# A change to a kernel

A Trainium2 kernel in raw Bass. Each change is traced through the code before it is run; then its result is given, and at the end why.

## The inputs

From the reference program:

~~~python
D_MODEL = 2048
BATCH = 1
SEQ = 256
DEPTH = 1
N_META = 16
CHUNK = 64
NORM_EPS = 1e-6
NEG_BIG = -1e30
F_FLOOR = 1e-12
BRANCH_WIDTH = 1024
N_BRANCH = 3
A_HEADS = 8
A_DK = 128
A_DV = BRANCH_WIDTH // A_HEADS
B_HEADS = 4
B_DQK = 128
B_DV = BRANCH_WIDTH // B_HEADS
B_CONV = 4
C_HEADS = 16
C_DH = BRANCH_WIDTH // C_HEADS
C_DECAY_RANK = 64
C_ICLR_RANK = 64
C_LN_EPS = 64e-5
SPLITS = (
    A_HEADS * A_DK, A_HEADS * A_DK, BRANCH_WIDTH, BRANCH_WIDTH,
    B_HEADS * B_DQK, B_HEADS * B_DQK, BRANCH_WIDTH, BRANCH_WIDTH,
    B_HEADS, B_HEADS, BRANCH_WIDTH,
    BRANCH_WIDTH, BRANCH_WIDTH, BRANCH_WIDTH, C_DECAY_RANK, C_ICLR_RANK,
    BRANCH_WIDTH,
    D_MODEL, D_MODEL, D_MODEL,
)
N_IN = sum(SPLITS)
C_SHIFT_WIDTH = 3 * BRANCH_WIDTH + C_DECAY_RANK + C_ICLR_RANK
_first_inputs = first_inputs
_narrow_inputs = first_inputs
DEPTH_2 = 2
D_MIX = 2 * D_MODEL
EPS = 1e-6
POOL_WIDTH = D_MIX // 4
POOL_WINDOWS = (2, 4, 8, 16)
POOL_GROUP = POOL_WIDTH // 4
def setup_inputs(seed=0):
    out = dict(first_inputs(seed))
    for name, value in second_inputs(seed + 1).items():
        if name != "x":
            out[name + "_2"] = value
    return out
def setup_inputs(seed=0):
    import zlib
    import numpy as np
    out = dict(_drawn_inputs(seed))
    spreads = {}
    factors = {'meta_tokens_2': 8.0,
     'pre_norm_w_2': 6.095,
     'post_norm_w_2': 8.0,
     'pool_scale_2': 8.0,
     'conv_b_2': 64.0,
     'dt_bias_2': 4.188,
     'a_log_2': 15.417,
     'd_skip_2': 64.0,
     'ssd_norm_w_2': 64.0}
    for name, (base, spread) in spreads.items():
        noise = np.random.default_rng([zlib.crc32(name.encode()), seed]).standard_normal(out[name].shape)
        drawn = base * np.exp(spread * noise) if base else spread * noise
        out[name] = jnp.asarray(drawn.astype(out[name].dtype))
    for name, factor in factors.items():
        out[name] = (out[name] * factor).astype(out[name].dtype)
    return out
~~~

## The kernel

This version passes the check below. Parts that the changes do not touch are left out, as marked.

~~~python
from contextlib import ExitStack
import numpy as np
import concourse.bass as bass
from concourse import mybir
ALU = mybir.AluOpType
ACT = mybir.ActivationFunctionType
F32 = mybir.dt.float32
U8 = mybir.dt.uint8
AX_X = mybir.AxisListType.X
P = 128
D = 2048
KT = D // P
SEQ, META = 256, 16
T = SEQ + META
TT = [(0, 128), (128, 128), (256, 16)]
W8 = 8
SLOTS = 4
BLK = 256
# ... lines 19 to 28 left out
G_COL = CZ_COL + 1024
LEVELS = [1, 2, 4, 8, 16, 32, 64]
C = 64
# ... lines 32 to 64 left out
DT2_COL, Q2_COL, K2_COL, AG2_COL, IK2_COL = 7168, 7200, 8224, 8736, 10784
# ... lines 66 to 70 left out
def vector_columns(stacks):
    at = {}
    for g, stack in enumerate(stacks):
        row = 0
        for name, n in stack:
            at[name] = g * P + row
            row += n
    return at
# ... lines 79 to 85 stand in the diff
    for d in (128, 64):
        rot = d // 4
# ... lines 88 to 103 left out
class Turn:
    def __init__(self):
        self.n = 0
    def go(self, k=1):
        self.n += k
        return self.n
    def now(self, more=0):
        return self.n + more
# ... lines 112 to 115 left out
def build(nc, ins, out):
# ... lines 117 to 119 left out
    with ctx:
# ... lines 121 to 125 left out
        xnT = sb("xnT", [P, KT, T])
        merged = sb("merged", [P, KT, T])
        ring = sb("ring", [P, SLOTS, KT, BLK])
        G = sb("G", [P, 7, W8, T])
        tok = sb("tok", [P, 3072])
        wk = sb("wk", [P, 8, T])
        fc = sb("fc", [P, FCW])
        lev8 = sb("lev8", [P, (1 + len(LEVELS)) * P], U8)
        pv = sb("pv", [P, 2 * P])
        sm = sb("sm", [P, 384])
# ... lines 136 to 142 left out
        PVC = vector_columns(PV1)
# ... lines 144 to 147 left out
        bank = [ctx.enter_context(nc.psum_tensor(f"bank{i}", [P, 512], F32)) for i in range(8)]
        g = [G[:, i] for i in range(7)]
        def flat(a):
            return a.rearrange("p a t -> p (a t)")
        def real(a):
            return a[:, :, META:T]
        S = {name: sem(name) for name in NAMES}
        w_loaded = [S[f"w_loaded{s}"] for s in range(SLOTS)]
        proj_full, proj_free = S["proj_full"], S["proj_free"]
        br_full, br_free = S["br_full"], S["br_free"]
        work_full, work_free = S["work_full"], S["work_free"]
        turn_full, turn_free = S["turn_full"], S["turn_free"]
        count = {e: Counts() for e in ("sp", "pe", "act", "dve", "pool")}
        tiles = {e: count[e]["tiles"] for e in ("sp", "pe", "act", "dve")}
        work = {e: count[e]["work"] for e in ("pe", "dve")}
        work["act"] = Turn()
        turns = {e: count[e]["turns"] for e in ("pe", "act")}
        uses = {"pe": [count["pe"][f"slot{s}"] for s in range(SLOTS)]}
# ... lines 166 to 168 left out
        gain_rows, first_row = hT[0:KT, 2, 0:P], flat(wk)[:, 1408:1408 + T]
# ... lines 170 to 174 left out
        def wbank(n):
            return bank[2 + (n - 1) % 4]
        def tbank(n):
            return bank[6 + (n - 1) % 2]
        last_use = [None] * SLOTS
        def slot_load(sp, s, src, k=KT, width=BLK):
            if last_use[s]:
                sp.wait_ge(*last_use[s])
            elif s == 0:
                q = k // 4
                sp.dma_start(ring[:, s, 0:q], src[:, 0:q]).then_inc(S["w_q0"], 16)
                sp.dma_start(ring[:, s, q:2 * q], src[:, q:2 * q]).then_inc(S["w_q1"], 16)
                for i in range(2):
                    sp.dma_start(x_tok[i][:, D // 2:D], x[0, i * P:(i + 1) * P, D // 2:D]).then_inc(S[f"x{i}_in"], 16)
                sp.dma_start(ring[:, s, 2 * q:3 * q], src[:, 2 * q:3 * q]).then_inc(S["w_q2"], 16)
                sp.dma_start(ring[:, s, 3 * q:k], src[:, 3 * q:k]).then_inc(w_loaded[s], 16)
                return
            sp.dma_start(ring[:, s, 0:k, 0:width], src).then_inc(w_loaded[s], 16)
        def section_load(sp, w, col, n):
            wv = w.rearrange("(k p) n -> p k n", p=P)
            t0 = tiles["sp"].go(8 * n) - 8 * n
# ... lines 196 to 207 left out
            last_use[1] = (proj_full, tiles["sp"].go(n))
        def section_pe(pe, n, rhs, first=0):
# ... lines 210 to 220 left out
        def raw_section_pe(pe, step, second=None):
            for t in range(8):
                s, j = t // 2, t % 2
                if j == 0 and (t or not second):
                    pe.wait_ge(w_loaded[s], 16 * uses["pe"][s].go())
# ... lines 226 to 228 left out
                for k in range(KT):
                    if t == 0:
                        step(k)
                    if t == 2:
                        pe.wait_ge(S["xn_ready"], count["pe"]["xn_ready"].go())
# ... lines 234 to 244 stand in the diff
            v.wait_ge(proj_full, t0 + 1)
            out(0).then_inc(proj_free, 1)
            v.wait_ge(proj_full, t0 + 2)
            for k in range(8):
                normalise(k)
            out(1).then_inc(proj_free, 1)
            v.drain()
            v.nop().then_inc(S["seam_out"], 1)
            for k in range(8, KT):
                normalise(k)
        def section_act(act, n, dst, function=ACT.Copy, scale=1.0, first=0):
            t0 = tiles["act"].go(8 * n) - 8 * n
            with act.Fori(0, n) as i:
                for j in range(8):
# ... lines 259 to 264 stand in the diff
        def norm_bank(act):
            u = norm_uses[count["act"]["norms"].go() - 1]
            act.wait_ge(work_full, u)
            return wbank(u)
        def rms_root_act(act, first=0):
            row = sm[:, first:T]
            act.preload_act_table(ACT.Ln)
            act.activation(row, norm_bank(act)[:, first:T], ACT.Ln, bias=eps[:, 0:1]).then_inc(work_free, 1)
            act.drain()
            act.activation(row, row, ACT.Exp, scale=-0.5).then_inc(S["rms_rstd"], 1)
# ... lines 275 to 319 left out
        def merge_dve(v, b):
            v.wait_ge(proj_free, tiles["dve"].go(KT) + 2)
            with v.Fori(0, KT // 4) as i:
                for j in range(4):
                    gate, dst = hT[:, bass.ds(i * 4 + j, 1), META:T], merged[:, bass.ds(i * 4 + j, 1), META:T]
# ... lines 325 to 337 left out
        def sums_pe(pe, src, n, weights, per=1, first=0):
# ... lines 339 to 495 left out
            v.tensor_tensor(lt, raw, raw, ALU.subtract).then_inc(S["lb_in"], 1)
# ... lines 497 to 838 left out
        first = flat(hT[:, 4:KT])
# ... lines 840 to 1032 left out
            def wait():
                act.wait_ge(S["rk_in"], rk["act"]["in"].go())
# ... lines 1035 to 1104 left out
            def to(name):
                v.drain()
                v.nop().then_inc(S[name], 1)
# ... lines 1108 to 1374 left out
        def block_end_dve(v):
            tiles["dve"].go(KT)
            def accumulate(t):
                v.wait_ge(S["rms_sq"], count["dve"]["rms_sq"].go())
                sq, own, both = squares1[:, t, META:T], acc_own[:, META:T], acc_both[:, META:T]
# ... lines 1380 to 1409 left out
            v.tensor_scalar(c, wbank(work["dve"].n)[:, META:T], EPS, None, ALU.add).then_inc(work_free, 1)
# ... lines 1411 to 1415 left out
            v.tensor_tensor(n, wbank(work["dve"].n)[:, META:T], n, ALU.mult).then_inc(work_free, 1)
            v.drain()
            v.nop().then_inc(S["rows_in"], 1)
            v.wait_ge(S["rms_rstd"], rstd.go())
            v.tensor_tensor(c, n, l_row[:, META:T], ALU.add)
# ... lines 1421 to 1427 stand in the diff
            v.drain()
# ... lines 1429 to 1434 left out
        PVC2 = vector_columns(PV2)
        y_pool, rest = merged[:, 0:8], merged[:, 8:16]
        pool_w = flat(wk)[:, 0:2048].rearrange("p (k n) -> p k n", n=256)
        rows = rest[0:32]
        DT, ZZ, TM, DA = 0, 1, 2, 3
        cs_two = sb("cs", [P, 3, T])
        cs = cs_two[0:32]
        SSD_AT = [0, 272, 416]
        L_END = 432
        PARTS = [(0, 16), (16, 144), (144, T)]
        COLS = [(0, 0), (0, 1), (0, 2), (1, 1), (1, 2), (2, 2)]
        cols2 = sm[:, 0:288].rearrange("p (a h) -> p a h", h=32)
        bias2, alog2 = sm[0:32, 320:321], sm[0:32, 321:322]
# ... lines 1448 to 1455 left out
        exps = tok[:, 0:W8 * T].rearrange("p (a t) -> p a t", t=T)
# ... lines 1457 to 1467 left out
        q_, iq_, kv_ = g[1], g[0], g[6]
        attn, a_gate = g[2], rest
        kv_k, kv_i, iw_row = kv_[:, 0:2], kv_[:, 4:5], cs_two[32:48, 1, :]
        ROPE_TILES = [(q_, j, "A") for j in range(8)] + [(iq_, j, "I") for j in range(8)] + \
                     [(kv_k, 0, "A"), (kv_k, 1, "A"), (kv_i, 0, "I")]
# ... lines 1473 to 1478 stand in the diff
        def begin(layer):
            return META if layer == LAST else 0
        def vec2(name, n, at=0):
            return pv[:, PVC2[name] + at:PVC2[name] + at + n]
# ... lines 1483 to 1490 left out
        def layers_load(sp):
            for layer in range(LAYERS):
                for s in range(SLOTS):
                    last_use[s] = (proj_full, tiles["sp"].now(2 * s + 2 - 8))
                def cols(c, n):
                    return w2_rows[:, bass.ds(layer * KT, KT), c:c + n]
                def section(c0, n):
                    t0 = tiles["sp"].go(8 * n) - 8 * n
                    for s in range(SLOTS):
                        slot_load(sp, s, cols(c0 + s * BLK, BLK))
                    if n > 1:
                        with sp.Fori(0, n - 1) as i:
                            for s in range(SLOTS):
                                sp.wait_ge(proj_full, i * 8 + (t0 + 2 * s + 2))
                                sp.dma_start(ring[:, s], w2_rows[:, bass.ds(layer * KT, KT),
                                                                 bass.ds(i * (SLOTS * BLK) + (c0 + (SLOTS + s) * BLK), BLK)])\
# ... lines 1507 to 1520 stand in the diff
                    slot_load(sp, s, cols(K2_COL + s * BLK, BLK))
                    last_use[s] = (proj_full, tiles["sp"].go(2))
                sp.wait_ge(*last_use[2])
                for at in (0, 64):
                    sp.dma_start(ring[:, 2, :, at:at + 64], cols(IK2_COL, 64)).then_inc(w_loaded[2], 16)
                last_use[2] = (proj_full, tiles["sp"].go(2))
                t0 = tiles["sp"].go(16) - 16
# ... lines 1528 to 1547 left out
                tiles["sp"].go(16)
        def layers_pool(pool):
            pool.dma_start(meta2, ins["meta_tokens_2"]).then_inc(S["meta2_in"], 16)
            pool.dma_start(tables, ins["rope"]).then_inc(S["rope_in"], 16)
            for layer in range(LAYERS):
# ... lines 1553 to 1572 left out
                for i, (t0, n) in enumerate(TQ):
                    if i > 0:
                        pool.wait_ge(S["score_ready"], c["score_ready"].go())
                        sc = scratch[0][:, 0:t0 + n]
                        pool.affine_select(out=sc, in_=sc, compare_op=ALU.is_ge, fill=-1e30, base=t0,
                                           pattern=[[-1, t0 + n]], channel_multiplier=1).then_inc(S["score_masked"], 1)
                    pool.wait_ge(S["top_ready"], c["top_ready"].go())
                    kp = keep[0:n, i, 0:t0 + n]
                    pool.affine_select(out=kp, in_=kp, compare_op=ALU.is_ge, fill=-1e30, base=t0,
                                       pattern=[[-1, t0 + n]], channel_multiplier=1).then_inc(S["keep_ready"], 1)
        def layers_pe(pe):
            def use():
                pe.wait_ge(work_free, work["pe"].go())
                return wbank(work["pe"].n)
            def turn():
                pe.wait_ge(turn_free, turns["pe"].go())
# ... lines 1589 to 1603 stand in the diff
                return mm
            def tile(s, c, m, first=0):
                pe.wait_ge(proj_free, tiles["pe"].go())
                b = bank[(tiles["pe"].n - 1) % 2]
                project(b[0:m, first:T], s, c, m, first).then_inc(proj_full, 1)
            def loaded(s, parts=1):
                pe.wait_ge(w_loaded[s], 16 * uses["pe"][s].go(parts))
            for layer in range(LAYERS):
                m0 = begin(layer)
                if layer:
                    b = use()
                    norm_uses.append(work["pe"].n)
                    def step(k):
# ... lines 1617 to 1619 left out
                            mm.then_inc(work_full, 1)
# ... lines 1621 to 1631 stand in the diff
                    b = use()
                    for k in range(2):
# ... lines 1634 to 1641 stand in the diff
                    pe.transpose(b[0:n, 32 * i:32 * (i + 1)], rows[:, DT, t0:t0 + n], eye[0:32, 0:32])
                for a, (i, part) in enumerate(COLS):
                    t0, n = TT[i]
                    mm = pe.transpose(b[0:n, 32 * (3 + a):32 * (4 + a)], cs[:, part, t0:t0 + n], eye[0:32, 0:32])
                mm.then_inc(work_full, 1)
                def group_sums(gr):
                    b = use()
                    wait("sq_sum")
                    pe.matmul(b[:, m0:T], ones, G[:, 2 + gr // 2, 4 * (gr % 2), m0:T], start=True, stop=True).then_inc(work_full, 1)
# ... lines 1651 to 1792 left out
            for k in range(KT):
                wait("out_tile")
                q, jj = k // 4, k % 4
# ... lines 1796 to 1802 left out
        def layers_act(act):
            def wait(name, k=1):
                act.wait_ge(S[name], count["act"][name].go(k))
# ... lines 1806 to 1808 left out
            def section(n, dst, first=0):
                t0 = tiles["act"].go(8 * n) - 8 * n
                with act.Fori(0, n) as i:
                    for j in range(8):
                        act.wait_ge(proj_full, i * 8 + (t0 + (j + 1)))
                        act.activation(dst[:, bass.ds(i * 8 + j, 1), first:T], bank[j % 2][:, first:T].unsqueeze(1), ACT.Copy)\
                           .then_inc(proj_free, 1)
            def tile(dst, m, first=0):
                act.wait_ge(proj_full, tiles["act"].go())
                act.activation(dst[:, first:T], bank[(tiles["act"].n - 1) % 2][0:m, first:T], ACT.Copy)\
                   .then_inc(proj_free, 1)
# ... lines 1820 to 1822 left out
            for layer in range(LAYERS):
                m0 = begin(layer)
                if layer:
                    pre = vec2("pre_norm_w_2", 16)
                    for k in range(KT):
                        wait("h_tile")
                        act.activation(squares[:, k, :], hT[:, k, :], ACT.Square, scale=SQ).then_inc(S["rms_sq"], 1)
                        act.activation(xnT[:, k, :], hT[:, k, :], ACT.Copy, scale=pre[:, k:k + 1]).then_inc(S["raw_in"], 1)
                    rms_root_act(act)
# ... lines 1832 to 1870 stand in the diff
                            b = turned()
                            act.activation(tok3[0:n, i, 512 * q:512 * q + 512], b[0:n, :], ACT.Copy).then_inc(turn_free, 1)
                    done()
                    for pair in range(8):
                        wait("b2_in")
                        for hh, d in enumerate(decay):
                            h = 16 * half + 2 * pair + hh
                            for a, n, at, p0, p1 in decay_pieces(m0):
                                act.activation(d[0:n, at:at + p1 - p0], steps_at[hh][0:n, p0:p1], ACT.Relu,
                                               bias=cols2[0:n, 3 + a, h:h + 1], scale=-1.0)
# ... lines 1881 to 1885 left out
                        wait("sq_in")
# ... lines 1887 to 1949 left out
        def layers_dve(v):
            def wait(name, k=1):
                v.wait_ge(S[name], count["dve"][name].go(k))
# ... lines 1953 to 1955 left out
            def to(name):
                v.drain()
                v.nop().then_inc(S[name], 1)
# ... lines 1959 to 1964 left out
            def in_g(n):
                v.wait_ge(proj_free, tiles["dve"].go(n) + 2)
            ones_row = ones[:, 0:1]
            for layer in range(LAYERS):
# ... lines 1969 to 1971 left out
                if layer:
# ... lines 1973 to 2083 stand in the diff
                    r0 = 0 if dst is kv_k or dst is kv_i else m0
                    live, half, cos, sin = (slice(0, 32), 16, cosA, sinA) if kind == "A" else (slice(0, 96), 8, cosI, sinI)
                    t, d = partner[live, r0:T], dst[live, j, r0:T]
# ... lines 2087 to 2103 left out
                v.nop().then_inc(S["b2_pe"], 1)
                if layer == 0:
                    wait("rope_in", 16)
# ... lines 2107 to 2109 left out
                v.tensor_copy(cols2[0:16, 8, :], bb[0:16, 8, :])
                v.tensor_copy(cols2[:, 0:2, :], bb[:, 0:2, :])
# ... lines 2112 to 2118 stand in the diff
                        xt = tok3[0:n, i, :].rearrange("p (h d) -> p h d", d=64)
                        v.tensor_tensor(xt, xt, cols2[0:n, i, 16 * half:16 * half + 16].unsqueeze(2).to_broadcast([n, 16, 64]),
                                        ALU.mult)
                    to("b2_pe")
                    for gr in range(2 * half, 2 * half + 2):
# ... lines 2124 to 2130 left out
                        for pair in range(4):
                            for hh in range(2):
                                d = decay[hh]
                                wait("b2_act")
# ... lines 2135 to 2259 left out
            last_use[1] = (proj_full, tiles["sp"].go(2))
# ... lines 2261 to 2269 left out
            t0 = tiles["sp"].go(16) - 16
# ... lines 2271 to 2417 left out
        def _(v):
# ... lines 2419 to 2424 left out
            for k in range(KT):
                v.wait_ge(turn_full, k + 1)
                v.tensor_scalar(xnT[:, k, :], tbank(k + 1)[:, 0:T], gain[:, k:k + 1], None, ALU.mult).then_inc(turn_free, 1)
# ... lines 2428 to 2432 left out
            v.drain()
            v.nop().then_inc(S["diag_ready"], 1)
# ... lines 2435 to 2441 stand in the diff
            v.wait_ge(S["levels_in"], 16)
            v.tensor_copy(lev8[:], flat(wk)[:, 0:8 * P])
# ... lines 2444 to 2476 left out
~~~

## The check

Each version is built for the chip and then run in the instruction-level simulator with its race detector on. The run must end, and the outputs must be finite and agree with the reference within bounds. A version can fail by a data race, a semaphore race, a deadlock, NaN or inf, wrong values, a read of memory that it has not written, or a refusal by the build. The simulator fills memory that was never written with NaN and refuses most reads of bytes that still belong to an earlier tile.

## Change 1, to the kernel above

~~~diff
--- before.py
+++ after.py
@@ -79,7 +79,7 @@
 NAMES = [f"w_loaded{s}" for s in range(SLOTS)] + """
 proj_full proj_free br_full br_free work_full work_free turn_full turn_free heads_done merge_done meta_sq meta_h
 const_in stack_in stack_zero w_q0 w_q1 w_q2 x0_half x1_half warm_in gain_in gain_turned gain_ready row_full x0_in x1_in m_in eye_in levels_in x_sq x_rstd diag_ready x_back bias_in vectors_turned vectors_ready rms_sq rms_acc rms_rstd rows_in xn_ready raw_in seam_out h_tile out_tile out_full out_last y_tile y_ready
-lb_in lb_exp tok_ready hg_exp hg_in hg_m ml_act ml_in ml_pe rk_act rk_in rk_pe rk_tok rk_free ups_in exp_in exp_used conv_in sq_in sq_done sq_sum meta2_in p2_in pw_in rope_in ssd_done act_pe score_ready score_masked top_ready keep_ready relu_ready relu_used b2_act b2_in b2_pe out_ready out_done
+lb_in lb_exp tok_ready hg_exp hg_in hg_m ml_act ml_in ml_pe rk_act rk_in rk_pe rk_tok rk_free ups_in exp_in exp_used conv_in conv_out sq_in sq_done sq_sum meta2_in p2_in pw_in rope_in ssd_done act_pe score_ready score_masked top_ready keep_ready relu_ready relu_used st_full st_act st_dve st_sum st_turned b2_act b2_in b2_pe out_ready out_done
 """.split()
 def rope_tables():
     out = []
@@ -234,11 +234,11 @@
                     mm = pe.matmul(bank[j][:, 0:T], ring[:, s, k, j * P:(j + 1) * P], xnT[:, k, :],
                                    start=(k == 0), stop=(k == KT - 1))
                 mm.then_inc(proj_full, 1)
-        def raw_tiles_dve(v, row, m0):
+        def raw_tiles_dve(v, row, m0, into):
             def out(j):
                 if m0:
-                    v.tensor_copy(g[0][:, j, 0:m0], bank[j][:, 0:m0])
-                return v.tensor_tensor(g[0][:, j, m0:T], bank[j][:, m0:T], row, ALU.mult)
+                    v.tensor_copy(into[:, j, 0:m0], bank[j][:, 0:m0])
+                return v.tensor_tensor(into[:, j, m0:T], bank[j][:, m0:T], row, ALU.mult)
             def normalise(k):
                 v.tensor_tensor(xnT[:, k, m0:T], xnT[:, k, m0:T], row, ALU.mult).then_inc(S["xn_ready"], 1)
             t0 = tiles["dve"].now()
@@ -259,6 +259,97 @@
                     act.wait_ge(proj_full, i * 8 + (t0 + j + 1))
                     act.activation(dst[:, bass.ds(i * 8 + j, 1), first:T], bank[j % 2][:, first:T].unsqueeze(1), function,
                                    scale=scale).then_inc(proj_free, 1)
+        HALF = KT // 2
+        MID = META + P
+        units = {e: Turn() for e in ("pe", "act", "dve")}
+        unit_slots = []
+        sum_space = ring[:, SLOTS - 1].rearrange("p k c -> p (k c)")
+        sums = [sum_space[:, 1024 * i:1024 * (i + 1)].rearrange("p (k c) -> p k c", c=P) for i in range(3)]
+        def quarters(s):
+            w = ring[:, s]
+            return w[:, 0:HALF, 0:P], w[:, HALF:KT, 0:P], w[:, 0:HALF, P:2 * P], w[:, HALF:KT, P:2 * P]
+        def unit_pe(pe, s, lo, x12, x22, x21, x11, skip=0):
+            n = units["pe"].go() - 1
+            t = tiles["pe"].go(1 + skip) - skip
+            own, other = bank[(t - 1) % 2], bank[t % 2]
+            u = uses["pe"][s].go()
+            unit_slots.append((s, u))
+            a11, a12, a21_less, a22 = quarters(s)
+            s1, s2, s4 = sums
+            def product(out_, weights, x, start):
+                for k in range(HALF):
+                    mm = pe.matmul(out_, weights[:, k, :], x(k), start=(start and k == 0), stop=(k == HALF - 1),
+                                   skip_group_check=True)
+                return mm
+            pe.wait_ge(w_loaded[s], 16 * u)
+            pe.wait_ge(proj_free, t)
+            if n:
+                pe.wait_ge(S["st_dve"], 3 * n)
+            product(own[:, lo:MID], a11, lambda k: xnT[:, k, lo:MID], True).then_inc(S["st_full"], 1)
+            pe.wait_ge(proj_free, t + 1)
+            product(other[:, lo:MID], a12, lambda k: xnT[:, HALF + k, lo:MID], True).then_inc(S["st_full"], 1)
+            pe.wait_ge(S["st_act"], 3 * n + 1)
+            pe.wait_ge(S["st_sum"], 4 * n + 2)
+            product(own[:, META:MID], s2, lambda k: x22[:, k, :], False).then_inc(S["st_full"], 1)
+            pe.wait_ge(S["st_dve"], 3 * n + 1)
+            product(other[:, MID:T], s1, lambda k: x12[:, k, :], True).then_inc(S["st_full"], 1)
+            pe.wait_ge(S["st_act"], 3 * n + 2)
+            pe.wait_ge(S["st_sum"], 4 * n + 3)
+            product(own[:, lo:MID], a21_less, lambda k: x21[:, k, lo:MID], False).then_inc(S["st_full"], 1)
+            pe.wait_ge(S["st_act"], 3 * n + 3)
+            pe.wait_ge(S["st_sum"], 4 * n + 4)
+            product(other[:, MID:T], s4, lambda k: xnT[:, HALF + k, MID:T], False).then_inc(S["st_full"], 1)
+            pe.wait_ge(S["st_dve"], 3 * n + 2)
+            product(own[:, lo:MID], a22, lambda k: x11[:, k, lo:MID], False).then_inc(proj_full, 1 + skip)
+        def unit_first_act(act, d1, lo):
+            n, own = units["act"].now(), bank[tiles["act"].now() % 2]
+            act.wait_ge(S["st_full"], 6 * n + 1)
+            act.activation(d1[:, lo:MID], own[:, lo:MID], ACT.Copy).then_inc(S["st_act"], 1)
+        def unit_middle_act(act, d1, d2):
+            n, own, other = units["act"].now(), bank[tiles["act"].now() % 2], bank[(tiles["act"].now() + 1) % 2]
+            act.wait_ge(S["st_full"], 6 * n + 3)
+            act.activation(d1[:, MID:T], own[:, META:MID], ACT.Copy).then_inc(S["st_act"], 1)
+            act.wait_ge(S["st_full"], 6 * n + 4)
+            act.activation(d2[:, MID:T], other[:, MID:T], ACT.Copy).then_inc(S["st_act"], 1)
+        def unit_last_act(act, d2, lo, skip=0):
+            own = bank[tiles["act"].now() % 2]
+            units["act"].go()
+            act.wait_ge(proj_full, tiles["act"].go(1 + skip))
+            act.activation(d2[:, lo:MID], own[:, lo:MID], ACT.Copy).then_inc(proj_free, 1 + skip)
+        def unit_sums12_dve(v, n, part):
+            s, u = unit_slots[n]
+            a11, a12, a21, a22 = quarters(s)
+            s1, s2, s4 = sums
+            if part == 0:
+                v.wait_ge(w_loaded[s], 16 * u)
+                if n:
+                    v.wait_ge(S["st_full"], 6 * (n - 1) + 4)
+                v.tensor_tensor(s1, a21, a22, ALU.add).then_inc(S["st_sum"], 1)
+                v.drain()
+            else:
+                v.tensor_tensor(s2, s1, a11, ALU.subtract).then_inc(S["st_sum"], 1)
+        def unit_sums34_dve(v, n):
+            s, u = unit_slots[n]
+            a11, a12, a21, a22 = quarters(s)
+            s1, s2, s4 = sums
+            v.tensor_tensor(a21, a11, a21, ALU.subtract).then_inc(S["st_sum"], 1)
+            v.drain()
+            if n:
+                v.wait_ge(S["st_full"], 6 * (n - 1) + 6)
+            v.tensor_tensor(s4, a12, s2, ALU.subtract).then_inc(S["st_sum"], 1)
+        def unit_ends_dve(v, d1, d2, lo, which):
+            n, own, other = units["dve"].now(), bank[tiles["dve"].now() % 2], bank[(tiles["dve"].now() + 1) % 2]
+            if which == 0:
+                v.wait_ge(S["st_full"], 6 * n + 2)
+                v.wait_ge(S["st_act"], 3 * n + 1)
+                v.tensor_tensor(d1[:, lo:MID], d1[:, lo:MID], other[:, lo:MID], ALU.add).then_inc(S["st_dve"], 1)
+            elif which == 1:
+                v.wait_ge(S["st_full"], 6 * n + 5)
+                v.wait_ge(S["st_act"], 3 * n + 3)
+                v.tensor_tensor(d2[:, MID:T], d2[:, MID:T], own[:, META:MID], ALU.add).then_inc(S["st_dve"], 1)
+            else:
+                v.wait_ge(S["st_full"], 6 * n + 6)
+                v.tensor_tensor(d1[:, MID:T], d1[:, MID:T], other[:, MID:T], ALU.add).then_inc(S["st_dve"], 1)
         SQ = float(D) ** -0.5
         WARM = 8
         norm_uses = []
@@ -1421,7 +1512,7 @@
             v.drain()
             v.nop().then_inc(S["rows_in"], 1)
             v.wait_ge(S["rms_rstd"], rstd.go())
-            raw_tiles_dve(v, c, META)
+            raw_tiles_dve(v, c, META, g[6])
             v.drain()
             for k in range(KT):
                 v.scalar_tensor_tensor(hT[:, k, META:T], hT[:, k, META:T], gf[:, k:k + 1], r1, ALU.mult, ALU.mult)
@@ -1473,6 +1564,27 @@
         EARLY = 2
         squares = G[:, 0:2].rearrange("p a b t -> p (a b) t")
         out_sb = [flat(G[:, 2 + i])[:, 0:D] for i in range(2)]
+        UNITS = 28
+        EXPS = 4
+        POOL_V = g[6]
+        x12 = flat(rest[:, 4:8])[:, 0:8 * P].rearrange("p (k t) -> p k t", t=P)
+        x22 = flat(g[0])[:, 0:8 * P].rearrange("p (k t) -> p k t", t=P)
+        x21 = flat(g[0])[:, 8 * P:8 * P + 8 * MID].rearrange("p (k t) -> p k t", t=MID)
+        x11 = tok[:, EXPS * T:EXPS * T + 8 * MID].rearrange("p (k t) -> p k t", t=MID)
+        unit_cols = [1024 + BLK * u for u in range(12)] + [4096 + BLK * u for u in range(12)] + \
+                    [Q2_COL + BLK * u for u in range(4)]
+        def unit_slot(u):
+            return (u + 1) % 3
+        def unit_skip(u):
+            return 1 if u == 11 else 0
+        def unit_tile(t):
+            if t < 24:
+                return G[:, 1 + t // W8, t % W8, :]
+            if t < 48:
+                return G[:, 4 + (t - 24) // W8, t % W8, :]
+            return q_[:, t - 48, :]
+        def unit_from(u, m0):
+            return 0 if 12 <= u < 24 else m0
         LAST = LAYERS - 1
         gpost = sm[:, 354:370]
         out_banks = []
@@ -1507,14 +1619,16 @@
                                   .then_inc(w_loaded[s], 16)
                     for s in range(SLOTS):
                         last_use[s] = (proj_full, t0 + (8 * (n - 1) + 2 * s + 2))
-                section(0, 2)
-                section(2048, 2)
-                sp.wait_ge(*last_use[1])
+                section(0, 1)
+                sp.wait_ge(*last_use[0])
                 for at, c0, n in ((0, DT2_COL, 32), (32, IK2_COL + 64, 16)):
-                    sp.dma_start(ring[:, 1, :, at:at + n], cols(c0, n)).then_inc(w_loaded[1], 16)
-                last_use[1] = (proj_full, tiles["sp"].go(2))
-                section(4096, 3)
-                section(Q2_COL, 1)
+                    sp.dma_start(ring[:, 0, :, at:at + n], cols(c0, n)).then_inc(w_loaded[0], 16)
+                last_use[0] = (proj_full, tiles["sp"].go())
+                for u in range(UNITS):
+                    s = unit_slot(u)
+                    slot_load(sp, s, cols(unit_cols[u], BLK))
+                    last_use[s] = (proj_full, tiles["sp"].go(1 + unit_skip(u)))
+                last_use[SLOTS - 1] = (proj_full, tiles["sp"].now())
                 section(AG2_COL + 1024, 1)
                 section(AG2_COL, 1)
                 for s in range(2):
@@ -1589,15 +1703,6 @@
                 return tbank(turns["pe"].n)
             def wait(name, k=1):
                 pe.wait_ge(S[name], count["pe"][name].go(k))
-            def section(n, first=0):
-                at = [u.go(n) - n for u in uses["pe"]]
-                t0 = tiles["pe"].go(8 * n) - 8 * n
-                with pe.Fori(0, n) as i:
-                    for s in range(SLOTS):
-                        pe.wait_ge(w_loaded[s], i * 16 + (at[s] * 16 + 16))
-                        for j in range(2):
-                            pe.wait_ge(proj_free, i * 8 + (t0 + (2 * s + j + 1)))
-                            project(bank[j][:, first:T], s, j * P, P, first).then_inc(proj_full, 1)
             def project(out_, s, c, m, first=0):
                 for k in range(KT):
                     mm = pe.matmul(out_, ring[:, s, k, c:c + m], xnT[:, k, first:T], start=(k == 0), stop=(k == KT - 1))
@@ -1621,11 +1726,11 @@
                         wait("raw_in")
                     pe.wait_ge(proj_free, tiles["pe"].now(2))
                     raw_section_pe(pe, step)
-                section(1, m0)
-                section(2, m0)
-                loaded(1, 2)
-                pe.wait_ge(proj_free, tiles["pe"].go(2) - 1)
-                project(bank[0][0:48, 0:T], 1, 0, 48).then_inc(proj_full, 2)
+                loaded(0, 2)
+                tile(0, 0, 48)
+                wait("st_turned")
+                for u in range(12):
+                    unit_pe(pe, unit_slot(u), unit_from(u, m0), x12, x22, x21, x11, unit_skip(u))
                 wait("pw_in", 16)
                 wait("b2_pe")
                 for j in range(W8):
@@ -1634,8 +1739,8 @@
                         mm = pe.matmul(b[:, m0:T], pool_w[:, 2 * (j // 2) + k, (j % 2) * P:(j % 2 + 1) * P],
                                        y_pool[:, 2 * (j // 2) + k, m0:T], start=(k == 0), stop=(k == 1))
                     mm.then_inc(work_full, 1)
-                section(3)
-                section(1, m0)
+                for u in range(12, UNITS):
+                    unit_pe(pe, unit_slot(u), unit_from(u, m0), x12, x22, x21, x11, unit_skip(u))
                 wait("b2_pe")
                 b = use()
                 for i, (t0, n) in enumerate(TT):
@@ -1832,39 +1937,56 @@
                 tiles["act"].go(2)
                 wait("seam_out")
                 for j in range(2, W8):
-                    tile(g[0][:, j, :], P)
-                def exp_slot():
+                    tile(POOL_V[:, j, :], P)
+                def sigmoid_slot():
                     n = count["act"]["exp_used"].go() - 1
-                    if n >= W8:
-                        act.wait_ge(S["exp_used"], n - W8 + 1)
-                    return exps[:, n % W8, :]
-                def gate_tile(dst):
-                    act.wait_ge(proj_full, tiles["act"].go())
-                    b = bank[(tiles["act"].n - 1) % 2][:, m0:T]
-                    act.activation(dst[:, m0:T], b, ACT.Copy)
-                    act.activation(exp_slot()[:, m0:T], b, ACT.Exp, scale=-1.0).then_inc(proj_free, 1)
-                def conv_exp(t):
+                    if n >= EXPS:
+                        act.wait_ge(S["exp_used"], n - EXPS + 1)
+                    return exps[:, n % EXPS, :]
+                def gate_sigmoid(t):
+                    act.wait_ge(S["st_dve"], 3 * (UNITS * layer + t // 2) + 3)
+                    act.activation(sigmoid_slot()[:, m0:T], unit_tile(t)[:, m0:T], ACT.Sigmoid).then_inc(S["exp_in"], 1)
+                def conv_first(t):
+                    if t >= W8:
+                        act.wait_ge(S["exp_used"], 48 * layer + 24 + t - W8 + 1)
+                    act.wait_ge(S["st_dve"], 3 * (UNITS * layer + 12 + t // 2) + 3)
+                    cw, cbias = PVC2["conv_w_2"], PVC2["conv_b_2"]
+                    act.activation(wk[:, t % W8, :], unit_tile(24 + t), ACT.Identity, bias=pv[:, cbias + t:cbias + t + 1],
+                                   scale=pv[:, cw + 72 + t:cw + 73 + t]).then_inc(S["conv_out"], 1)
+                def conv_sigmoid(t):
                     wait("conv_in")
-                    act.activation(exp_slot(), wk[:, t % W8, :], ACT.Exp, scale=-1.0).then_inc(S["exp_in"], 1)
-                for j in range(3 * W8):
-                    gate_tile(G[:, 1 + j // W8, j % W8, :])
-                wait("b2_in")
-                act.wait_ge(proj_full, tiles["act"].go(2))
-                act.activation(rows[:, DT, :], bank[0][0:32, 0:T], ACT.Copy)
-                act.activation(iw_row, bank[0][32:48, 0:T], ACT.Copy).then_inc(proj_free, 2)
-                for t in range(3 * W8):
-                    tile(G[:, 4 + t // W8, t % W8, :], P)
-                    if t:
-                        conv_exp(t - 1)
-                    if t == 2:
+                    act.activation(sigmoid_slot(), wk[:, t % W8, :], ACT.Sigmoid).then_inc(S["exp_in"], 1)
+                def first_part(u):
+                    act.drain()
+                    if 1 <= u <= 12:
+                        gate_sigmoid(2 * u - 2)
+                    if 14 <= u <= 25:
+                        conv_sigmoid(2 * (u - 14) + 1)
+                    if 13 <= u <= 24:
+                        conv_first(2 * (u - 13))
+                        conv_first(2 * (u - 13) + 1)
+                def second_part(u):
+                    if 1 <= u <= 12:
+                        gate_sigmoid(2 * u - 1)
+                    if 13 <= u <= 24:
+                        conv_sigmoid(2 * (u - 13))
+                    if u == 2:
                         wait("b2_in")
                         act.activation(rows[:, ZZ, :], rows[:, ZZ, :], ACT.Exp)
                         act.activation(alog2, alog2, ACT.Exp)
                         done()
-                for j in range(W8):
-                    tile(q_[:, j, :], P, m0)
-                    if j == 0:
-                        conv_exp(3 * W8 - 1)
+                act.wait_ge(proj_full, tiles["act"].go())
+                act.activation(rows[:, DT, :], bank[0][0:32, 0:T], ACT.Copy)
+                act.activation(iw_row, bank[0][32:48, 0:T], ACT.Copy).then_inc(proj_free, 1)
+                for u in range(UNITS):
+                    d1, d2, lo = unit_tile(2 * u), unit_tile(2 * u + 1), unit_from(u, m0)
+                    if u == 12:
+                        wait("b2_in")
+                    unit_first_act(act, d1, lo)
+                    first_part(u)
+                    unit_middle_act(act, d1, d2)
+                    second_part(u)
+                    unit_last_act(act, d2, lo, unit_skip(u))
                 for half in range(2):
                     for i, (t0, n) in enumerate(TT):
                         for q in range(2):
@@ -1973,111 +2095,158 @@
                     work["dve"].go()
                     count["dve"]["rms_sq"].go(KT)
                     wait("rms_rstd")
-                    raw_tiles_dve(v, sm[:, 0:T], 0)
+                    raw_tiles_dve(v, sm[:, 0:T], 0, g[6])
                 for half in range(2):
                     v.tensor_copy(dskip[64 * half:64 * half + 64, :],
                                   skips[64 * half:64 * half + 64, :].rearrange("p (a two) -> p a two", two=2)[:, :, half])
                 v.drain()
-                for j in range(W8):
-                    in_g(1)
-                    v.tensor_tensor_scan(rest[:, j, :], ones_row.to_broadcast([P, T]), g[0][:, j, :], 0.0, ALU.mult, ALU.add)
+                b11, b21, b12, b22 = (xnT[:, 0:HALF, META:MID], xnT[:, HALF:KT, META:MID], xnT[:, 0:HALF, MID:T],
+                                      xnT[:, HALF:KT, MID:T])
+                v.tensor_tensor(x12, b12, b11, ALU.subtract)
+                v.tensor_tensor(x21[:, :, META:MID], b22, b12, ALU.subtract)
+                v.tensor_scalar(x21[:, :, 0:META], xnT[:, 0:HALF, 0:META], -1.0, None, ALU.mult)
+                v.tensor_tensor(x22, b22, x12, ALU.subtract)
+                v.tensor_copy(x11[:, :, 0:META], xnT[:, HALF:KT, 0:META])
+                v.drain()
+                v.tensor_tensor(x11[:, :, META:MID], b21, x22, ALU.subtract)
+                to("st_turned")
+                base = tiles["dve"].go(W8 + 1) - W8 - 1
+                def pool(j):
+                    v.wait_ge(proj_free, base + j + 3)
+                    v.tensor_tensor_scan(g[5][:, j, :], ones_row.to_broadcast([P, T]), POOL_V[:, j, :], 0.0, ALU.mult, ALU.add)
                     v.drain()
                     if j % 2 == 0:
-                        continue
+                        return
                     i, w = j // 2, 2 << (j // 2)
-                    s2, y2, x2 = rest[:, 2 * i:2 * i + 2], y_pool[:, 2 * i:2 * i + 2], g[0][:, 2 * i:2 * i + 2]
+                    s2, y2, x2 = g[5][:, 2 * i:2 * i + 2], y_pool[:, 2 * i:2 * i + 2], POOL_V[:, 2 * i:2 * i + 2]
                     v.tensor_tensor(y2[:, :, w:T], s2[:, :, w:T], s2[:, :, 0:T - w], ALU.subtract)
                     v.tensor_tensor(y2[:, :, 0:w], s2[:, :, 0:w],
                                     const("inverse")[:, 0:w].unsqueeze(1).to_broadcast([P, 2, w]), ALU.mult)
                     v.drain()
                     v.scalar_tensor_tensor(y2[:, :, w:T], y2[:, :, w:T], 1.0 / w, x2[:, :, w:T], ALU.mult, ALU.subtract)
                     v.tensor_tensor(y2[:, :, 0:w], y2[:, :, 0:w], x2[:, :, 0:w], ALU.subtract)
-                to("b2_pe")
-                v.nop().then_inc(S["b2_in"], 1)
-                for j in range(3 * W8):
-                    in_g(1)
-                    z = G[:, 1 + j // W8, j % W8, m0:T]
-                    slot = exps[:, (count["dve"]["exp_used"].go() - 1) % W8, m0:T]
-                    v.tensor_scalar(slot, slot, 1.0, None, ALU.add)
-                    v.drain()
-                    v.reciprocal(slot, slot)
-                    v.drain()
+                def gate(t):
+                    wait("exp_in")
+                    slot = exps[:, (count["dve"]["exp_used"].go() - 1) % EXPS, m0:T]
+                    z = unit_tile(t)[:, m0:T]
                     v.tensor_tensor(z, z, slot, ALU.mult).then_inc(S["exp_used"], 1)
-                in_g(2)
                 def row(a):
                     return rows[:, a, :]
-                v.tensor_scalar(row(DT), row(DT), bias2, None, ALU.add)
-                v.drain()
-                v.scalar_tensor_tensor(row(ZZ), row(DT), -1.0, row(DT), ALU.mult, ALU.min)
-                to("b2_in")
-                for j in range(0, W8, 2):
-                    v.wait_ge(work_full, work["dve"].go(2))
-                    for jj in (j, j + 1):
-                        v.scalar_tensor_tensor(y_pool[:, jj, m0:T], wbank(work["dve"].n - 1 + jj - j)[:, m0:T],
-                                               vec2("pool_scale_2", 1, jj), g[1][:, jj, m0:T],
-                                               ALU.mult, ALU.mult).then_inc(work_free, 1)
-                v.drain()
-                def steps():
-                    wait("b2_act")
-                    v.tensor_scalar(row(TM), row(ZZ), 2.0, None, ALU.add)
-                    v.drain()
-                    v.reciprocal(row(TM), row(TM))
-                    v.drain()
-                    v.tensor_tensor(row(ZZ), row(ZZ), row(TM), ALU.mult)
-                    v.drain()
-                    v.tensor_tensor(row(TM), row(ZZ), row(ZZ), ALU.mult)
-                    v.drain()
-                    v.tensor_scalar(row(DA), row(TM), 1.0 / 17, 1.0 / 15, ALU.mult, ALU.add)
-                    v.drain()
-                    v.tensor_tensor(row(DA), row(DA), row(TM), ALU.mult)
-                    v.drain()
-                    for k in (13, 11, 9, 7, 5, 3):
-                        v.scalar_tensor_tensor(row(DA), row(DA), 1.0 / k, row(TM), ALU.add, ALU.mult)
+                def steps(part):
+                    if part == 0:
+                        v.tensor_scalar(row(DT), row(DT), bias2, None, ALU.add)
                         v.drain()
-                    v.scalar_tensor_tensor(row(DA), row(DA), 1.0, row(ZZ), ALU.add, ALU.mult)
-                    v.tensor_scalar(row(DT), row(DT), 0.0, None, ALU.max)
-                    v.drain()
-                    v.scalar_tensor_tensor(row(DT), row(DA), 2.0, row(DT), ALU.mult, ALU.add)
-                    v.drain()
-                    v.tensor_scalar(row(DA), row(DT), alog2, -1.0, ALU.mult, ALU.mult)
-                    v.drain()
-                    for t0, t1 in PARTS:
-                        v.tensor_tensor_scan(cs[:, 0, t0:t1], ones_row[0:32].to_broadcast([32, t1 - t0]),
-                                             rows[:, DA, t0:t1], 0.0, ALU.mult, ALU.add)
-                    v.drain()
-                    for q in range(1, 4):
-                        v.tensor_copy(cs_two[32 * q:32 * q + 32, 0, :], cs[:, 0, :])
-                    v.tensor_copy(cs[:, 1, 16:T], cs[:, 0, 16:T])
-                    v.tensor_copy(cs[:, 2, 144:T], cs[:, 0, 144:T])
-                    v.tensor_scalar(cs[:, 1, 0:16], cs[:, 0, 0:16], cs[:, 0, 15:16], None, ALU.subtract)
-                    v.drain()
-                    v.tensor_scalar(cs[:, 2, 0:144], cs[:, 1, 0:144], cs[:, 0, 143:144], None, ALU.subtract)
-                    v.drain()
-                cw, cbias = PVC2["conv_w_2"], PVC2["conv_b_2"]
+                        v.scalar_tensor_tensor(row(ZZ), row(DT), -1.0, row(DT), ALU.mult, ALU.min)
+                        to("b2_in")
+                    if part == 1:
+                        wait("b2_act")
+                        v.tensor_scalar(row(TM), row(ZZ), 2.0, None, ALU.add)
+                        v.drain()
+                        v.reciprocal(row(TM), row(TM))
+                        v.drain()
+                        v.tensor_tensor(row(ZZ), row(ZZ), row(TM), ALU.mult)
+                        v.drain()
+                    if part == 2:
+                        v.tensor_tensor(row(TM), row(ZZ), row(ZZ), ALU.mult)
+                        v.drain()
+                        v.tensor_scalar(row(DA), row(TM), 1.0 / 17, 1.0 / 15, ALU.mult, ALU.add)
+                        v.drain()
+                        v.tensor_tensor(row(DA), row(DA), row(TM), ALU.mult)
+                        v.drain()
+                    if part in (3, 4):
+                        for k in ((13, 11, 9) if part == 3 else (7, 5, 3)):
+                            v.scalar_tensor_tensor(row(DA), row(DA), 1.0 / k, row(TM), ALU.add, ALU.mult)
+                            v.drain()
+                    if part == 5:
+                        v.scalar_tensor_tensor(row(DA), row(DA), 1.0, row(ZZ), ALU.add, ALU.mult)
+                        v.tensor_scalar(row(DT), row(DT), 0.0, None, ALU.max)
+                        v.drain()
+                        v.scalar_tensor_tensor(row(DT), row(DA), 2.0, row(DT), ALU.mult, ALU.add)
+                        v.drain()
+                        v.tensor_scalar(row(DA), row(DT), alog2, -1.0, ALU.mult, ALU.mult)
+                        v.drain()
+                    if part == 6:
+                        for t0, t1 in PARTS:
+                            v.tensor_tensor_scan(cs[:, 0, t0:t1], ones_row[0:32].to_broadcast([32, t1 - t0]),
+                                                 rows[:, DA, t0:t1], 0.0, ALU.mult, ALU.add)
+                        v.drain()
+                    if part == 7:
+                        for q in range(1, 4):
+                            v.tensor_copy(cs_two[32 * q:32 * q + 32, 0, :], cs[:, 0, :])
+                        v.tensor_copy(cs[:, 1, 16:T], cs[:, 0, 16:T])
+                        v.tensor_copy(cs[:, 2, 144:T], cs[:, 0, 144:T])
+                    if part == 8:
+                        v.tensor_scalar(cs[:, 1, 0:16], cs[:, 0, 0:16], cs[:, 0, 15:16], None, ALU.subtract)
+                        v.drain()
+                        v.tensor_scalar(cs[:, 2, 0:144], cs[:, 1, 0:144], cs[:, 0, 143:144], None, ALU.subtract)
+                        v.drain()
+                cw = PVC2["conv_w_2"]
                 def conv(t):
-                    in_g(1)
-                    src, dst = G[:, 4 + t // W8, t % W8, :], wk[:, t % W8, :]
-                    v.tensor_scalar(dst, src, pv[:, cw + 72 + t:cw + 73 + t], pv[:, cbias + t:cbias + t + 1], ALU.mult, ALU.add)
+                    wait("conv_out")
+                    src, dst = unit_tile(24 + t), wk[:, t % W8, :]
                     for d in range(1, 4):
-                        v.drain()
                         at = cw + 24 * (3 - d) + t
                         v.scalar_tensor_tensor(dst[:, d:T], src[:, 0:T - d], pv[:, at:at + 1], dst[:, d:T], ALU.mult, ALU.add)
-                    to("conv_in")
+                        v.drain()
+                    v.nop().then_inc(S["conv_in"], 1)
                 def conv_silu(t):
                     wait("exp_in")
-                    slot = exps[:, (count["dve"]["exp_used"].go() - 1) % W8, :]
-                    v.tensor_scalar(slot, slot, 1.0, None, ALU.add)
-                    v.drain()
-                    v.reciprocal(slot, slot)
-                    v.drain()
-                    v.tensor_tensor(G[:, 4 + t // W8, t % W8, :], wk[:, t % W8, :], slot, ALU.mult).then_inc(S["exp_used"], 1)
-                for t in range(3 * W8):
-                    conv(t)
-                    if t:
-                        conv_silu(t - 1)
-                    if t == W8:
-                        steps()
-                conv_silu(3 * W8 - 1)
+                    slot = exps[:, (count["dve"]["exp_used"].go() - 1) % EXPS, :]
+                    v.tensor_tensor(unit_tile(24 + t), wk[:, t % W8, :], slot, ALU.mult).then_inc(S["exp_used"], 1)
+                def first_part(u):
+                    if u == 0:
+                        pool(W8 - 1)
+                        to("b2_pe")
+                    if u == 1:
+                        v.wait_ge(proj_free, base + W8 + 3)
+                        steps(0)
+                    if 2 <= u <= 13:
+                        gate(2 * u - 3)
+                    if 3 <= u <= 11:
+                        steps(u - 2)
+                    if 14 <= u <= 25:
+                        conv_silu(2 * (u - 14) + 1)
+                    if 13 <= u <= 24:
+                        conv(2 * (u - 13))
+                def second_part(u):
+                    if 1 <= u <= 12:
+                        gate(2 * u - 2)
+                    if 13 <= u <= 24:
+                        conv(2 * (u - 13) + 1)
+                        conv_silu(2 * (u - 13))
+                def pool_ends():
+                    for j in range(0, W8, 2):
+                        v.wait_ge(work_full, work["dve"].go(2))
+                        for jj in (j, j + 1):
+                            v.scalar_tensor_tensor(y_pool[:, jj, m0:T], wbank(work["dve"].n - 1 + jj - j)[:, m0:T],
+                                                   vec2("pool_scale_2", 1, jj), g[1][:, jj, m0:T],
+                                                   ALU.mult, ALU.mult).then_inc(work_free, 1)
+                    to("b2_in")
+                n0 = UNITS * layer
+                for j in range(W8 - 1):
+                    pool(j)
+                v.wait_ge(proj_full, base + W8)
+                unit_sums12_dve(v, n0, 0)
+                unit_sums12_dve(v, n0, 1)
+                unit_sums34_dve(v, n0)
+                for u in range(UNITS):
+                    n, d1, d2, lo = n0 + u, unit_tile(2 * u), unit_tile(2 * u + 1), unit_from(u, m0)
+                    unit_ends_dve(v, d1, d2, lo, 0)
+                    first_part(u)
+                    if u + 1 < UNITS:
+                        unit_sums12_dve(v, n + 1, 0)
+                    unit_ends_dve(v, d1, d2, lo, 1)
+                    if u + 1 < UNITS:
+                        unit_sums12_dve(v, n + 1, 1)
+                    unit_ends_dve(v, d1, d2, lo, 2)
+                    units["dve"].go()
+                    tiles["dve"].go(1 + unit_skip(u))
+                    if u + 1 < UNITS:
+                        unit_sums34_dve(v, n + 1)
+                    second_part(u)
+                    if u == 11:
+                        pool_ends()
+                v.wait_ge(proj_free, tiles["dve"].now() + 2)
                 v.drain()
                 def rope(n):
                     dst, j, kind = ROPE_TILES[n]
@@ -2112,7 +2281,6 @@
                 v.tensor_copy(cols2[:, 3:8, :], bb[:, 3:8, :]).then_inc(work_free, 1)
                 v.drain()
                 spread_steps(0)
-                in_g(W8)
                 for half in range(2):
                     wait("b2_act")
                     for i, (t0, n) in enumerate(TT):
@@ -2435,7 +2603,7 @@
             v.wait_ge(S["row_full"], 1)
             v.tensor_copy(first_row, bank[5][:, 0:T])
             v.drain()
-            raw_tiles_dve(v, first_row, 0)
+            raw_tiles_dve(v, first_row, 0, g[0])
             v.drain()
             v.wait_ge(S["vectors_ready"], 1)
             v.wait_ge(S["const_in"], 16)
~~~

### Trace

1. Hunks in order.
 - NAMES gains `conv_out`, `st_full`, `st_act`, `st_dve`, `st_sum`, `st_turned`.
 - `raw_tiles_dve` takes a destination `into`.
 - New unit helpers replace two 128-column tiles by seven half-size products over `ring` slots and banks 0 and 1. `sums` lives in ring slot 3.
 - The block end writes raw tiles to `g[6]`.
 - New views: `x12` in `rest[:, 4:8]`, `x22` and `x21` in `g[0]`, `x11` in `tok`; also unit tables.
 - SP loads 28 units through slots 1, 2, 0.
 - PE loses `section` and gains units.
 - ACT uses Sigmoid and takes the first conv term.
 - DVE builds the x operands, the sums and the ends, and spreads pool, steps, gate and conv over the units.
 - `in_g(W8)` goes; the first block keeps `g[0]`.

2. Is the algebra right? S1=A21+A22, S2=S1-A11, A21 becomes A11-A21, S4=A12-S2. x12=B12-B11, x22=B22-x12, x21=B22-B12, x11=B21-x22.
 - own = A11·B11 + S2·x22 gives U2. Adding (A11-A21)·x21 gives U3, and A22·x11 gives C21.
 - d1 low = P1+P2. d1 high = U2+P5+S4·B22. d2 high = P5+U3. All four are the Winograd results.
 - Meta columns: x21 is -X1 and x11 is X2, so own = A11X1-(A11-A21)X1+A22X2 = A21X1+A22X2. Correct.

3. Do the accumulate bits hold? P1 starts on `own[:, lo:MID]`, setting bits of those columns; P6 on `META:MID` and P7 then add. P5 restarts `other` and clears the bank's bits, but by the Trainium skill's PSUM page no data. P2 there has also been read: `pe.wait_ge(S["st_dve"], 3 * n + 1)` precedes P5. P3 then adds to P5. The flags fit.

4. Can two engines meet in one bank?
 - P6 into own waits `st_act` 3n+1, after ACT's P1 copy. P7 waits 3n+2, after ACT's U2 copy.
 - P3 into other waits 3n+3, after ACT's P5 copy. The last product waits `st_dve` 3n+2, after DVE's U3 read.
 - DVE's read of own waits `st_act` 3n+3, so ACT is out of both banks, and ACT's last read needs `proj_full`, which follows that DVE read.
 - The next unit's own is this other: `st_dve` 3n covers it. Its other is this own: `proj_free` t+1 covers that. No same-bank pair remains unordered.

5. Tile counts per layer: SP 8+1+28+1=38. PE has 8 raw, 1, then 28 units with unit 11 counting two, 38. ACT and DVE likewise 38. With an even base, `tile(0, 0, 48)` lands in bank 0, where ACT reads `bank[0]`. Unit 0 has t=base+10, own bank 1; DVE's `now()` is base+9, also bank 1. At unit 11 `proj_free` goes from t+1 to t+3; unit 12 has t'=t+2, waits t+2 then t+3, and uses the same own bank. These agree with both increments of `1 + skip`.

6. Weights: `section(0, 1)` loads all slots, then slot 0 takes two DMAs, matched by `loaded(0, 2)`, which waits for the full total. Units 0, 1, 2 take slots 1, 2, 0; each reload waits its `last_use`. Columns 1024..4095, 4096..7167 and 7200..8223 match the old sections. Is slot 3 free for `sums`? DVE waits `proj_full` base+8, when all raw tiles have been multiplied; the next DMA there waits for unit 27's `proj_full`.

7. Overwrites of sums: S1 for n+1 waits `st_full` 6n+4, after P5 and hence after P6 read S2. S2 is written after `unit_ends_dve(..., 1)` has waited 6n+5. S4 waits 6n+6. Read-after-write on DVE: `v.drain()` stands between S1 and S2, and another between S2 and S4. A21 is overwritten in the unit's own slot, and only after S1 has read it.

8. Space: x22 is 1024 and x21 1152, 2176 together, exactly 8·272. x12 needs 1024 of 1088, away from `rows` at rest 0..3. Four sigmoid slots end at 1088 in `tok`, where x11 begins; it ends at 2240 of 3072. What else may occupy `tok` early is in lines left out.

9. Are all x operands ready? DVE waits raw tiles 1 and 2, for which PE read every `xnT` column after its writers; it then normalises and drains. x22 is drained before x11 subtracts it, and `to("st_turned")` meets `wait("st_turned")` before unit 0.

10. Does moving pool break a buffer? Raw values go to `g[6]`, scans to `g[5]`. Units 12 on first write G[4], 16 on G[5], 20 on G[6]; pool(7) runs in unit 0. Q units overwrite `g[1]` from unit 24, after `pool_ends` at 11. Whether block-end rows sit in `g[6]` is not printed.

11. Does ACT's `rows` write lose an order by dropping its earlier `wait("b2_in")`? That wait covered scans in `rest`; they now use `g[5]`. Older PE reads of merged precede the `proj_full` that ACT awaits.

12. `b2_in`: steps(0) in unit 1 meets ACT's wait in unit 2; `pool_ends` after 11 meets ACT's wait at 12. Two and two. `b2_act` comes in ACT's second part of 2 and is awaited by steps(1) at 3. `b2_pe` comes at unit 0, long before the pool matmuls.

13. Gate order: ACT makes 0,1,2...,23; DVE takes 0 in second part 1, 1 in first part 2, ..., 23 in first part 13. Tile 2u-1 is finished by ACT's last copy of unit u-1, and `act.drain()` in first part u precedes its sigmoid. The d1 halves are covered by `st_dve` +3.

14. Conv order at u=13: ACT conv_first 0 and 1; DVE conv(0) signals, ACT conv_sigmoid(0) after its middle, DVE conv(1), conv_silu(0). At u=14 ACT takes sigmoid 1, DVE silu 1. The last is silu 23 at u=25. Is there a cycle? From u=14 on DVE's first part needs only ACT's first part, which needs DVE's previous second part; no backward wait appears. `pool_w` in wk is dead: PE multiplied it before unit 12, which conv_first awaits through `st_dve`.

15. Build: `unit_slots` is filled while PE is traced and indexed by DVE; `norm_uses` likewise is filled by PE and indexed in `norm_bank`, and the final DVE body stands last of the printed code. Removing PE's `section` is harmless unless an unseen line calls it. For the removed `in_g(W8)`, `v.wait_ge(proj_free, tiles["dve"].now() + 2)` stands before rope.

16. Weighing: no fault was found on the printed lines. The riskiest access is the reuse of own by `product(own[:, META:MID], s2, ...)` while ACT copies P1; `pe.wait_ge(S["st_act"], 3 * n + 1)` closes it. Remaining doubt lies in unseen occupants of `g[6]` and `tok`, and in the extra fp32 rounding of the subtractions. A pass is the forecast.

Verdict before the run: it passes the check (chance of passing: 75 in 100).

### Result

The version failed with a data race.

~~~text
RaceCondition: Single-core race (core 0)
READ(merged) without proper synchronization with prior op WRITE(merged) which is DVE instruction #882, but this READ is only synchronized with DVE instructions through #881.
Prior Instruction I-19434 : DVE TensorTensor out=[dt.float32@merged_set+3264:[[4352, 128], [1, 1024]]] in=[dt.float32@xnT_set+144:[[4352, 128], [272, 8], [1, 128]], dt.float32@xnT_set+16:[[4352, 128], [272, 8], [1, 128]]] op=AluOpType.subtract 
Current Instruction I-19437 : DVE TensorTensor out=[dt.float32@G_set:[[15232, 128], [1, 1024]]] in=[dt.float32@xnT_set+2320:[[4352, 128], [272, 8], [1, 128]], dt.float32@merged_set+3264:[[4352, 128], [1, 1024]]] op=AluOpType.subtract 
~~~

## Trying a fix

The message names a write of `merged` by DVE instruction #882, a subtract of two `xnT` views into 1024 elements, and a DVE subtract into `G` that reads those elements while ordered only through #881. They are `v.tensor_tensor(x12, b12, b11, ALU.subtract)` and `v.tensor_tensor(x22, b22, x12, ALU.subtract)`, both added by the change. Only the two `x21` writes stand between them, with no drain or wait. Issue order does not make the earlier result visible, as the Trainium skill's page "VectorE: DVE Perf Modes" warns. Step 9 checked only the later drain, between `x22` and `x11`. The repair needs completion of `x12` before `x22` reads it; a drain directly before that reader supplies it. The printed `sums`, `pool`, `steps` and `conv` chains already drain before their dependent reads.

~~~diff
--- before.py
+++ after.py
@@ -2106,4 +2106,5 @@
                 v.tensor_tensor(x21[:, :, META:MID], b22, b12, ALU.subtract)
                 v.tensor_scalar(x21[:, :, 0:META], xnT[:, 0:HALF, 0:META], -1.0, None, ALU.mult)
+                v.drain()
                 v.tensor_tensor(x22, b22, x12, ALU.subtract)
                 v.tensor_copy(x11[:, :, 0:META], xnT[:, HALF:KT, 0:META])
~~~

The new drain completes `x12` before `x22` reads it, and the existing drain still completes `x22` before `x11`. It changes no semaphore count and takes no space, and it waits only for earlier DVE work, so it brings no deadlock. The reported race should go. What remains is a second fault hidden behind this early stop: an occupant of `tok` or `g[6]` in lines left out, or values outside the bounds after the extra subtractions. The printed handshakes balance, so a pass is likelier. Chance of passing: 77 in 100.

The patched version passed the check.

The run confirms that one drain before the `x22` line closes the race and that the patched version passes the check; it was not run on a chip. The patch cures the fault and gives up no part of the change. A drain directly after the `x12` line would be another place to mend it.

## Why change 1 failed

Program order on DVE does not count as order for a read after a write; the message applies that rule, and the Trainium skill's VectorE page agrees. Nothing protected these lines before the change, which added the whole chain.

Harm on a chip is unclear: that page measured stale reads between consecutive operations, removed by one intervening DVE operation. Two stand here, which points to the checker alone, but this shape is not run on a chip.

The trace in hindsight. The forecast of a pass was wrong at step 9. It says "x22 is drained before x11 subtracts it" and takes the x operands as ready, but it checks only the second link of the chain. The first link, `x12` into `x22`, was never tested, although step 2 had written x22=B22-x12.

Step 7 applied the right test to the links S1 into S2 and S2 into S4, finding a drain for each, so the same walk over the six lines before `v.tensor_tensor(x11[:, :, META:MID], b21, x22, ALU.subtract)` would have found the race. The trace's tile counts and its sizes for `x22`, `x21`, `x11` and the sigmoid slots recount correctly. The verdict of step 16 that no fault was found on the printed lines does not stand. Step 16 also left the remaining doubt in unseen occupants of `g[6]` and `tok` and in rounding, while both racing lines are printed in the diff. The patched version, with one drain added, passed without any change for those doubts.

To carry over. When a change adds a chain of Vector operations, pair every operand with its last write on the same engine and find a drain or semaphore wait between the two. Unrelated instructions in between did not satisfy the race detector here.
